# A change to a kernel

A Trainium2 kernel in Tile for eight cores. Each change is traced through the code before it is run; then its result is given, and at the end why.

## The inputs

From the reference program:

~~~python
D_MODEL = 2048
BATCH = 1
SEQ = 256
DEPTH = 2
N_MEM = 256
NUM_MIXERS = 2
N_A = (DEPTH + 1) // 2
N_B = DEPTH // 2
MIX_WIDTH = (3 * D_MODEL) // 4
XA_HEADS = 4
XA_WIDTH = D_MODEL - MIX_WIDTH
XA_DIM = XA_WIDTH // XA_HEADS
HGRN_HEAD_DIM = 128
HGRN_HEADS = MIX_WIDTH // HGRN_HEAD_DIM
GLA_HEADS = 4
GLA_KEY_WIDTH = MIX_WIDTH // 2
GLA_DK = GLA_KEY_WIDTH // GLA_HEADS
GLA_DV = MIX_WIDTH // GLA_HEADS
GLA_GATE_RANK = 16
GLA_GATE_NORMALIZER = 16.0
CHUNK = 64
D_FF = ((8 * D_MODEL // 3 + 255) // 256) * 256
EPS = 1e-6
HGRN_IN = 4 * MIX_WIDTH + XA_WIDTH
GLA_IN = 2 * GLA_KEY_WIDTH + 2 * MIX_WIDTH + GLA_GATE_RANK + XA_WIDTH
kernel_name = "hgrn2_gla_interleaved_memxattn_trunk"
_drawn_inputs = setup_float32
def setup_float32(seed: int = 0) -> dict:
    key = jax.random.key(0)
    ks = jax.random.split(key, 20)
    f32 = jnp.float32
    def nrm(k, shape, scale):
        return jax.random.normal(k, shape, f32) * scale
    def gain(k, shape):
        return 1.0 + 0.02 * jax.random.normal(k, shape, f32)
    return {
        "x": jax.random.normal(ks[0], (BATCH, SEQ, D_MODEL), f32),
        "mem": jax.random.normal(ks[1], (BATCH, N_MEM, D_MODEL), f32),
        "norm_mix": gain(ks[2], (DEPTH, D_MODEL)),
        "norm_ffn": gain(ks[3], (DEPTH, D_MODEL)),
        "norm_mem": gain(ks[4], (D_MODEL,)),
        "norm_final": gain(ks[5], (D_MODEL,)),
        "hgrn_w_in": nrm(ks[6], (N_A, D_MODEL, HGRN_IN), D_MODEL ** -0.5),
        "hgrn_lb_logits": nrm(ks[7], (N_A, MIX_WIDTH), 0.5),
        "hgrn_onorm": gain(ks[8], (N_A, HGRN_HEAD_DIM)),
        "gla_w_in": nrm(ks[9], (N_B, D_MODEL, GLA_IN), D_MODEL ** -0.5),
        "gla_w_gk": nrm(ks[10], (N_B, GLA_GATE_RANK, GLA_KEY_WIDTH), GLA_GATE_RANK ** -0.5),
        "gla_b_gk": nrm(ks[11], (N_B, GLA_KEY_WIDTH), 0.01),
        "gla_onorm": gain(ks[12], (N_B, GLA_DV)),
        "w_mem_kv": nrm(ks[13], (DEPTH, D_MODEL, 2 * XA_WIDTH), D_MODEL ** -0.5),
        "w_out": nrm(ks[14], (DEPTH, D_MODEL, D_MODEL), D_MODEL ** -0.5),
        "w_gate_up": nrm(ks[15], (DEPTH, D_MODEL, 2 * D_FF), D_MODEL ** -0.5),
        "w_down": nrm(ks[16], (DEPTH, D_FF, D_MODEL), D_FF ** -0.5),
    }
def setup_float32(seed=0):
    import zlib
    import numpy as np
    out = dict(_drawn_inputs(seed))
    spreads = {}
    factors = {'norm_ffn': 2.727,
     'norm_mem': 8.0,
     'norm_final': 7.528,
     'hgrn_onorm': 4.132,
     'gla_b_gk': 25.355,
     'gla_onorm': 40.937}
    for name, (base, spread) in spreads.items():
        noise = np.random.default_rng([zlib.crc32(name.encode()), seed]).standard_normal(out[name].shape)
        drawn = base * np.exp(spread * noise) if base else spread * noise
        out[name] = __import__('jax').numpy.asarray(drawn.astype(out[name].dtype))
    for name, factor in factors.items():
        out[name] = (out[name] * factor).astype(out[name].dtype)
    return out
def setup_inputs():
    return {k: jnp.asarray(v).astype(jnp.bfloat16) for k, v in setup_float32(0).items()}
~~~

## The kernel

This version passes the check below. Parts that the changes do not touch are left out, as marked.

~~~python
import concourse.bass as bass
from concourse import mybir
from concourse.masks import make_identity
BF = mybir.dt.bfloat16
F32 = mybir.dt.float32
ALU = mybir.AluOpType
AF = mybir.ActivationFunctionType
AX = mybir.AxisListType.X
D = 2048
T = 128
KT = 16
MIXW = 1536
FF = 704
EPS = 1e-6
ALL = [list(range(8))]
PIECE = 1024
HOP = 140
class Op:
    def __init__(self, eng, name, fn, args, kw):
        self.eng, self.fn, self.args, self.kw, self.ready = eng, fn, args, kw, None
        if "out" in kw:
            outs, rest = [kw["out"]], list(args)
# ... lines 23 to 25 left out
        for k, v in kw.items():
            if k == "accum_out":
                outs.append(v)
            elif k != "out" and hasattr(v, "tensor"):
                src.append(v)
        self.outs, self.src = [span(a) for a in outs], [span(a) for a in src]
# ... lines 32 to 34 left out
        if eng == "PE":
            self.cols = n * (2 if name == "matmul" and kw["rhs"].dtype == F32 else 1)
            self.cost = max(32, self.cols) * 0.515
            if any(h == 1 << 30 for _, _, h in self.src):
                self.cost = max(self.cost, 106)
        elif eng == "DVE":
            self.cost = (130 if name == "scalar_tensor_tensor" else 62) + n * (0.53 if name in ("tensor_scalar_max",) else 2.0 if name == "tensor_tensor_scan" else 1.06)
        elif eng == "ACT":
            fixed = [187 if hasattr(kw.get("bias"), "tensor") else 0, 144 if hasattr(kw.get("scale"), "tensor") else 0,
                     94 if name == "activation" else 51]
# ... lines 45 to 47 left out
def span(a):
    name, sz = a.tensor.name, 4 if a.dtype == F32 else 2
    if not isinstance(a.offset, int):
        return name, 0, 1 << 30
    lo = a.offset % a.ap[0][0] if a.ap[0][0] else a.offset
    return name, lo * sz, (lo + sum(st * (n - 1) for st, n in a.ap[1:]) + 1) * sz
class Token:
    count = 0
    def __init__(self):
        Token.count += 1
        self.tensor, self.name = self, f"token{Token.count}"
class Eng:
    def __init__(self, obj, eng):
        self.obj, self.eng = obj, eng
    def __getattr__(self, name):
        fn = getattr(self.obj, name)
        return lambda *a, **k: Op(self.eng, name, fn, a, k)
class Alloc:
    def __init__(self, tag, shape, name, dt=F32, reserve=0):
        self.tag, self.shape, self.name, self.dt, self.reserve = tag, shape, name, dt, reserve
class Sched:
    def __init__(self, psum):
        self.psum, self.live, self.freed = psum, {t: 0 for t in psum}, {t: [0] for t in psum}
        self.tag, self.free_at, self.wr, self.rd, self.ev, self.th, self.n = {}, {}, {}, {}, {}, [], 0
        self.free_at["DMA"], self.now = 1000, 0
        self.depth = 1060 * 1024
        self.cols, self.sent, self.wait = {}, {}, {}
    def load(self, o, n, small):
        t0 = max(self.free_at["DMA"], self.now + 1300)
        t = t0 + n / 333 * (2 if small else 1)
        self.free_at["DMA"] = t
        nm, lo, hi = span(o)
        self.wr.setdefault(nm, []).append((lo, hi, t + 900, "DMA"))
    def fire(self, name):
        self.ev[name] = self.now
    def spawn(self, prio, gen):
        self.n += 1
        th = {"p": prio, "n": self.n, "g": gen, "t": self.now, "x": None}
        self.step(th, None, True)
    def release(self, ap):
        nm = ap.tensor.name
        tag = self.tag.pop(nm)
        self.live[tag] -= 1
        self.freed[tag].append(max([r[2] for r in self.rd.get(nm, [])] + [r[2] for r in self.wr.get(nm, [])] + [0]))
    def step(self, th, val, first=False):
        try:
            x = next(th["g"]) if first else th["g"].send(val)
        except StopIteration:
            if not first:
                self.th.remove(th)
            return
        th["x"] = x
        if first:
            self.th.append(th)
    def ready(self, op, t):
        for nm, lo, hi in op.src:
            for a, b, e, g in self.wr.get(nm, ()):
                if a < hi and lo < b:
                    t = max(t, e + (HOP if g != op.eng else 0))
        for nm, lo, hi in op.outs:
            for rec in (self.wr, self.rd):
                for a, b, e, g in rec.get(nm, ()):
                    if a < hi and lo < b and g != op.eng:
                        t = max(t, e + HOP)
        return t
    def issue(self, th, op, t):
        self.now = t
        if op.eng == "PE":
            w = int(t // 3413)
            gap, o = t - self.free_at.get("PE", 0), op.args[0]
            if gap > 1000 and hasattr(op, "spare"):
                for i in range(int((gap - 300) * 0.6 / 66)):
                    self.warm(op.spare, False)
                    self.cols[w] = self.cols.get(w, 0) + 128
            elif gap > 1000 and op.kw.get("start") and o.dtype == F32 and len(o.shape) == 2 and o.shape[-1] >= 128:
                for i in range(int((gap - 300) * 0.6 / 66)):
                    self.warm(o[:, 0:128], True)
                    for j in range(3):
                        self.cols[w - j] = self.cols.get(w - j, 0) + (128 if (w - j) * 3413 < t - i * 110 < (w - j + 1) * 3413 else 0)
# ... lines 127 to 131 left out
        for rec, lst in ((self.rd, op.src), (self.wr, op.outs)):
            for nm, lo, hi in lst:
                old = rec.setdefault(nm, [])
                old[:] = [r for r in old if not (lo <= r[0] and r[1] <= hi)][-40:]
                old.append((lo, hi, e, op.eng))
        if op.eng == "POOL" and hasattr(op, "send"):
            nm, lo, hi = op.send
            i = self.sent[nm] = self.sent.get(nm, -1) + 1
            d = t + 60 + self.wait.get(nm.split("_")[0] + str(i), 1000)
            self.free_at["DMA"] = max(self.free_at["DMA"], d) + op.dur
            for rec in self.wr.values():
                rec[:] = [r[:2] + (r[2] + op.dur, "DMA") if r[3] == "DMA" and r[2] > d + 900 else r for r in rec]
            self.wr[nm] = [(0, 1 << 30, d + op.dur + 430 - HOP, "RDMA")]
        r = op.fn(*op.args, **op.kw)
        th["t"] = t
        self.step(th, r)
    def run(self):
        while self.th:
            cand = []
            for th in self.th:
                x = th["x"]
                if isinstance(x, str):
                    if x in self.ev:
                        cand.append((max(th["t"], self.ev[x]), th, None))
                elif isinstance(x, Alloc):
                    if self.live[x.tag] + x.reserve < self.psum[x.tag][1]:
                        cand.append((th["t"], th, None))
# ... lines 159 to 162 left out
            assert cand, [(t["x"] if isinstance(t["x"], str) else vars(t["x"]).get("name", "?")) for t in self.th]
            t, th, eng = min(cand, key=lambda c: (c[2] is not None, c[0], c[1]["p"]))
            x = th["x"]
            if isinstance(x, str):
                th["t"] = t
                self.now = max(t, self.now) if False else t
                self.step(th, None)
            elif isinstance(x, Alloc):
                pool, k = self.psum[x.tag]
                ap = pool.tile(x.shape, x.dt, name=x.name, tag=x.tag) if pool else Token()
# ... lines 173 to 178 left out
            else:
                best, slack = (t, th), 40 + (x.cost / 2 if eng != "PE" else 0)
                for c in cand:
                    if c[2] == eng and c[0] <= t + slack and c[1]["p"] < best[1]["p"]:
                        best = (c[0], c[1])
                t, th = best
# ... lines 185 to 190 left out
def input_shard_spec():
    return {}
def kernel(tc, ins, outs):
    nc = tc.nc
# ... lines 195 to 204 left out
    with ExitStack() as es:
        cst = es.enter_context(tc.tile_pool(name="cst", bufs=1))
        wp = es.enter_context(tc.tile_pool(name="wp", bufs=1))
        rp = es.enter_context(tc.tile_pool(name="rp", bufs=1))
        ap_ = es.enter_context(tc.tile_pool(name="act", bufs=1))
        pmm = es.enter_context(tc.tile_pool(name="pmm", bufs=5, space=bass.MemoryType.PSUM))
        psm = es.enter_context(tc.tile_pool(name="psm", bufs=3, space=bass.MemoryType.PSUM))
        wdmas = []
        def wdma(o, i):
# ... lines 214 to 220 left out
            for d, z in reversed(wdmas):
                tot += z
                if tot > S.depth and d is not ins_:
                    tc.add_manual_dep(ins_.ins, d.ins.name,
                                      mybir.DependencyInfo(mybir.DependencyClass.Sync, mybir.DependencyReason.DATA),
                                      reason="bounded prefetch queue")
                    break
            return ins_
        def act_t(shape, dt, tag, bufs=1):
            return ap_.tile(shape, dt, name=tag, tag=tag, bufs=bufs)
        WAIT = {'Q00': 1123, 'X10': 2694, 'X00': 443, 'P00': 533, 'Q01': 799, 'P10': 2549, 'Q10': 370, 'P01': 1700, 'Q02': 1300, 'X01': 1300, 'X11': 2300, 'KVB0': 1200, 'Q11': 1800, 'P02': 750, 'Q03': 600, 'P11': 700, 'Q12': 370, 'P03': 370, 'Q04': 370, 'X02': 868, 'X12': 540, 'Q13': 370}
        S = Sched({"mm": (pmm, 5), "sm": (psm, 3), "fx": (None, 2)})
        S.wait = WAIT
        mm = Eng(nc.tensor, "PE").matmul
        tr = Eng(nc.tensor, "PE").transpose
        V, A, G = Eng(nc.vector, "DVE"), Eng(nc.scalar, "ACT"), Eng(nc.gpsimd, "POOL")
        def after(ns, op):
            op.late = ns
            return op
        def bc(ap, axis, n):
            u = ap.unsqueeze(axis)
            s = list(u.shape)
            s[axis] = n
            return u.to_broadcast(s)
        xh = []
        for h in range(2):
            t = wp.tile([128, D], BF, name=f"x{h}", tag=f"gu{h}")
# ... lines 248 to 254 left out
        vec = cst.tile([33, 128], BF, name="vec")
# ... lines 256 to 260 left out
        vec2 = cst.tile([12, 128], BF, name="vec2")
        nc.gpsimd.memset(vec2[:], 0.0)
        xo = cst.tile([128, 2, 256], BF, name="xo")
# ... lines 264 to 272 left out
        idf = cst.tile([128, 128], F32, name="idf")
        make_identity(nc, idf[:])
        idb = cst.tile([128, 128], BF, name="idb")
        nc.vector.tensor_copy(idb[:], idf[:])
        onf = cst.tile([128, 128], F32, name="onf")
        nc.gpsimd.memset(onf[:], 1.0)
        onb = cst.tile([128, 128], BF, name="onb")
        nc.gpsimd.memset(onb[:], 1.0)
        epst = cst.tile([128, 1], F32, name="epst")
        nc.gpsimd.memset(epst[:], EPS)
        one1 = cst.tile([128, 1], F32, name="one1")
        nc.gpsimd.memset(one1[:], 1.0)
        reg = cst.tile([128, 8], BF, name="reg")
        nc.gpsimd.memset(reg[:], 0.0)
        reg2 = cst.tile([128, 1], BF, name="reg2")
        nc.vector.tensor_copy(reg2[:], reg[:, bass.ds(par, 1)])
        regp = psm.tile([128, 512], F32, name="regp", tag="sm")
        nc.tensor.matmul(regp[0:8, 0:1], lhsT=reg[:], rhs=reg[:, bass.ds(part, 1)], start=True, stop=True)
        S.warm = lambda o, first: nc.tensor.matmul(o, lhsT=idb[:, 0:o.shape[0]], rhs=onb[:], start=first, stop=first,
                                                   skip_group_check=not first)
        msk = cst.tile([128, 128], F32, name="msk")
        nc.gpsimd.memset(msk[:], 1.0)
        nc.gpsimd.affine_select(out=msk[:], in_=msk[:], compare_op=ALU.is_ge, fill=0.0, base=0,
                                pattern=[[1, 128]], channel_multiplier=-1)
        w0 = {}
        def W(o, i):
            op = Op("SP", "load", wdma, (o, i), {})
            op.src, op.outs, op.cost = [], [], 0
            op.ready = S.free_at["DMA"] - 3200
            return op
        def now(gen):
            try:
                while True:
                    op = next(gen)
                    op.fn(*op.args)
                    if len(wdmas) > 12 and small:
                        o_, i_ = small.pop()
                        nc.sync.dma_start(out=o_, in_=i_)
                        S.load(o_, 40000, False)
            except StopIteration as e:
                return e.value
        def load_win(key, tag, col, width, src, splits=2):
            parts = []
            n = KT // splits
            for s in range(splits):
                t = wp.tile([128, n, width], BF, name=f"{key}_{s}", tag=tag[s] if isinstance(tag, tuple) else f"{tag}_{s}")
                m = min(n, PIECE // width)
                for q in range(0, n, m):
                    q1 = min(q + m, n)
                    yield W(t[:, q:q1], src[(s * n + q) * 128:(s * n + q1) * 128, col].rearrange("(k p) c -> p k c", p=128))
                parts.append(t)
            f = lambda k, lo, hi: parts[k // n][:, k % n, lo:hi]
            f.parts = parts
            return f
        hin = ins["hgrn_w_in"][0]
        c0 = nc.sync.snap(pid * 128 + head * 128)
        def load_w0(nm, off):
            w0[nm] = now(load_win("w0" + nm, "win" + nm, bass.ds(c0 + off, 256), 256, hin))
        load_w0("f", MIXW)
        load_w0("q", 0)
        load_w0("i", 2 * MIXW)
        memr = wp.tile([64, D], BF, name="memr", tag="gu2")
        pair = nc.sync.snap(pid // 4)
        for c_ in range(2):
            cs = slice(c_ * 1024, c_ * 1024 + 1024)
            wdma(memr[:, cs], ins["mem"][0, bass.ds((pid % 4) * 64, 64), cs])
        wk0 = wp.tile([128, KT, 256], BF, name="wk0", tag="dn1")
        memT = wp.tile([128, KT, 64], BF, name="memT", tag="dnx")
        memf = wp.tile([128, KT, 64], F32, name="memf", tag="gu7")
        mscr = wp.tile([64, D], BF, name="mscr", tag="gu3")
        memL = wp.tile([128, KT, 64], BF, name="memL", tag="gu4")
        def load_mat(o, src, col):
            for k0 in range(0, KT, 4):
                yield W(o[:, k0:k0 + 4], src[k0 * 128:(k0 + 4) * 128, col].rearrange("(k p) c -> p k c", p=128))
        wk, wv = [lambda k, lo: wk0[:, k, lo:lo + 128]], []
        def load_kv(l):
            kv = ins["w_mem_kv"][l]
            if l == 0:
                yield from load_mat(wk0, kv, bass.ds(pair * 256, 256))
            else:
                f = yield from load_win("wk1", ("gu0", "gu1"), bass.ds(pair * 256, 256), 256, kv)
                wk.append(lambda k, lo: f(k, lo, lo + 128))
            g = yield from load_win(f"wv{l}", ("gu5", "gu6") if l == 0 else ("gu2", "gu3"), bass.ds(pair * 256 + 512, 256), 256, kv)
            wv.append(lambda k, lo: g(k, lo, lo + 128))
        now(load_kv(0))
        w0["x"] = now(load_win("w0x", "winx", bass.ds(head * 128 + 4 * MIXW, 128), 128, hin))
        load_w0("g", 3 * MIXW)
        vc = cst.tile([128, 33], F32, name="vc")
        vc2 = cst.tile([128, 12], F32, name="vc2")
        def vecs():
            ps = yield Alloc("sm", [128, 512], "pvec")
            pv_ = ps.bitcast(BF)[:, 0:33]
            yield tr(pv_, vec[:], idb[0:33, 0:33])
            yield V.tensor_copy(vc[:], pv_)
            S.release(ps)
            S.fire("vc")
        def rs_from_tok(ss_tok, tag, bufs=2, rt=None, n=128, late=0):
            lt = act_t([128, 1], F32, tag + "l")
            yield A.activation(lt[0:n], ss_tok, AF.Ln, bias=epst[0:n], scale=1.0 / D)
            if rt is None:
                rt = act_t([128, 1], F32, tag + "r", bufs)[0:n]
            yield A.activation(rt, lt[0:n], AF.Exp, scale=-0.5)
            dg = act_t([128, 128], F32, "dg", 2)
            yield V.tensor_scalar_mul(dg[0:n, 0:n], idf[0:n, 0:n], rt)
            pb = yield Alloc("sm", [128, 128], "prs")
            yield after(late, mm(pb[:, 0:n], lhsT=onf[0:n, :], rhs=dg[0:n, 0:n], start=True, stop=True))
            rb = act_t([128, n], F32, tag + "b", bufs)
            yield V.tensor_copy(rb[:], pb[:, 0:n])
            S.release(pb)
            return rt, rb
        def gain_T(src, col, hi, lo, done, pr):
            n = [0]
            def low(ps0, ps, g):
                tf = act_t([128, 8, T], F32, "asrc", 2)
                ks = slice(g * 8, g * 8 + 8)
                for k in range(8):
                    yield A.activation(tf[:, k], ps[:, k], AF.Copy, scale=vc[:, col + g * 8 + k:col + g * 8 + k + 1])
                S.release(ps0)
                yield G.tensor_tensor(lo[:, ks, :], tf[:], hi[:, ks, :], ALU.subtract)
                n[0] += 1
                if n[0] == 2:
                    S.fire(done + "lo")
            yield "vc"
            for g in range(2):
                ps0 = yield Alloc("mm", [128, 512], "pT")
                ps = ps0.bitcast(BF).rearrange("p (k t) -> p k t", t=T)
                for k in range(8):
                    yield tr(ps[:, k, :], src[:, (g * 8 + k) * 128:(g * 8 + k + 1) * 128], idb[:])
                ks = slice(g * 8, g * 8 + 8)
                yield V.tensor_tensor(hi[:, ks, :], ps, bc(vc[:, col + g * 8:col + g * 8 + 8], 2, T), ALU.mult)
                S.spawn(pr, low(ps0, ps, g))
            S.fire(done)
        xT, rt0, rb0, hres = [None] * 2, [None] * 2, [None] * 2, [None] * 2
        rt0t = cst.tile([128, 2], F32, name="rt0t")
        xT2 = wp.tile([128, 2, KT, T], BF, name="xT2", tag="dn0")
        xL2 = wp.tile([128, 2, KT, T], BF, name="xL2", tag="wo")
        def xrs(h):
            ss = act_t([128, 1], F32, f"ssx{h}")
            yield A.activation(xL2[:, h].rearrange("p k t -> p (k t)"), xh[h][:], AF.Square, accum_out=ss[:])
            S.fire(f"xsq{h}")
            rt0[h], rb0[h] = yield from rs_from_tok(ss[:], f"rs{h}", rt=rt0t[:, h:h + 1])
            S.fire(f"rs0{h}")
        def xprep(h):
            xT[h] = xT2[:, h]
            yield f"xsq{h}"
            yield from gain_T(xh[h], 0, xT[h], xL2[:, h], f"xT{h}", 12)
        def late():
# ... lines 420 to 436 left out
        P_, Q_, X_ = [], [], []
        for h in range(2):
            P_.append(rp.tile([128, 8, 2, T], BF, name=f"P{h}"))
            Q_.append(rp.tile([128, 8, 258], BF, name=f"Q{h}"))
            X_.append(rp.tile([128, 8, T], BF, name=f"X{h}"))
        KVB = rp.tile([128, 8, 2, 128], BF, name="KVB")
        cc = es.enter_context(tc.collective(replica_groups=ALL, sems=23, shared_outs=[t[:] for t in P_ + Q_ + X_ + [KVB]]))
        sems = list(cc.sems)
        def send(dst, src, repeat=None, rearrange=None):
            s = sems.pop(0)
            op = Op("POOL", "send", lambda d, x: cc.remote_dma_broadcast_einops(d, x, remote_sem=s, repeat=repeat,
                                                                                 rearrange=rearrange), (dst, src), {})
            n = 2 * 128 * 8 if repeat else 2 * 128
            for d in src.shape[1:]:
                n *= d
            op.outs, op.cost, op.send, op.dur = [], 60, span(dst), n / 360
            inc = yield op
            return s, inc, dst
        def recv(tk):
            op = Op("POOL", "recv", lambda d: cc.wait_inc(tk[0], tk[1], acquire=[d]), (tk[2],), {})
            op.src, op.cost = list(op.outs), 60
            yield op
        KT0 = act_t([128, 256], F32, "KT0")
        KT1 = act_t([128, 256], BF, "KT1")
        Vt1 = act_t([128, 2, 128], BF, "Vt1")
        nc.gpsimd.memset(Vt1[:, :, 0:64], 0.0)
        V0t = act_t([128, 2, 128], BF, "kvm")
        km = act_t([128, 258], BF, "km")
        nc.gpsimd.memset(km[:, 256:258], 0.0)
        mrs = [None, None]
        def mem_rs():
            yield "xT1"
            ss = act_t([128, 1], F32, "ssm")
            yield A.activation(mscr[:], memr[:], AF.Square, accum_out=ss[0:64])
            mrs[:] = yield from rs_from_tok(ss[0:64], "rm", 1, n=64)
            S.fire("mrs")
        def mem_prep():
            yield "vc"
            yield "xT1"
            ps0 = yield Alloc("mm", [128, 512], "mT")
            ps = ps0.bitcast(BF).rearrange("p (k t) -> p k t", t=64)
            for k in range(KT):
                yield tr(ps[:, k, :], memr[:, k * 128:(k + 1) * 128], idb[0:64, 0:64])
            S.fire("memr")
            yield V.tensor_tensor(memf[:], ps, bc(vc[:, 16:32], 2, 64), ALU.mult)
            S.release(ps0)
            yield A.copy(memT[:], memf[:])
            S.fire("memT")
            yield V.tensor_tensor(memL[:], memf[:], memT[:], ALU.subtract)
            S.fire("memTlo")
        def mem_kv(l):
            mt = memT
            if l == 1:
                yield "xq0"
                yield "kvw0"
                mt = wp.tile([128, KT, 64], BF, name="memT1", tag="winx_0")
                yield G.tensor_copy(mt[:], memT[:])
                S.fire("memT1")
            yield "memT" if l == 0 else "wkv1"
            kp = yield Alloc("mm", [128, 2, 64], f"kp{l}")
            if l == 0:
                vp = yield Alloc("mm", [128, 2, 64], "vp0")
            def prod(ps, w, m, first, last):
                for u in range(2):
                    for k in range(KT):
                        yield after(2500 if l == 1 and first and u == k == 0 else 0, mm(ps[:, u], lhsT=w(k, u * 128), rhs=m[:, k, :], start=first and u == 0 and k == 0,
                                 stop=last and k == KT - 1, skip_group_check=True))
            yield from prod(kp, wk[l], mt, True, l == 1)
            if l == 0:
                yield from prod(vp, wv[l], memT, True, True)
                yield "memTlo"
                yield from prod(kp, wk[l], memL, False, True)
                S.fire("kvw0")
            yield "mrs"
            rb2 = bc(mrs[1][:], 1, 2)
            two = lambda ap: ap.rearrange("p (u t) -> p u t", u=2)
            if l == 0:
                kf = act_t([128, 128], F32, "htmp")
                yield V.tensor_tensor(two(kf[:]), kp[:], rb2, ALU.mult)
                yield V.tensor_copy(km[:, 0:128], kf[:])
                yield V.tensor_tensor(km[:, 128:256], kf[:], km[:, 0:128], ALU.subtract)
                S.release(kp)
                tkk = yield from send(Q_[0][:], km[:], repeat="R p f -> S p R f")
                vm = act_t([128, 128], BF, "vm")
                yield V.tensor_tensor(two(vm[:]), vp[:], rb2, ALU.mult)
                S.release(vp)
                tkv = yield from send(X_[1][:], vm[:], repeat="R p f -> S p R f")
                tks = [tkk, tkv]
            else:
                kvm = act_t([128, 2, 128], BF, "kvm")
                yield V.tensor_tensor(two(kvm[:, 0]), kp[:], rb2, ALU.mult)
                S.release(kp)
                vp = yield Alloc("mm", [128, 2, 64], "vp1")
                yield from prod(vp, wv[l], mt, True, True)
                S.fire("kvw1")
                yield V.tensor_tensor(two(kvm[:, 1]), vp[:], rb2, ALU.mult)
                S.release(vp)
                tks = [(yield from send(KVB[:], kvm[:], repeat="R p a f -> S p R a f"))]
            S.fire(f"kvs{l}")
            yield from recv(tks[0])
            quart = lambda ap: ap.rearrange("p (q c) -> p q c", c=64)
            vf = act_t([128, 2, T], BF, "xPT", 1)[:].rearrange("p m t -> p (m t)") if l == 0 else \
                act_t([128, 258], BF, "km")[:, 0:256]
            if l == 0:
                src = lambda o: Q_[0][:, bass.ds(pairv, 4), bass.ds(subv + o, 64)]
                yield V.tensor_tensor(quart(KT0[:]), src(0), src(128), ALU.add)
                S.fire("kv0")
                yield from recv(tks[1])
                yield V.tensor_copy(quart(vf), X_[1][:, bass.ds(pairv, 4), bass.ds(subv, 64)])
            else:
                kvb = KVB[:].rearrange("p r a f -> p r (a f)")
                src = lambda o: kvb[:, bass.ds(pairv, 4), bass.ds(subv + o, 64)]
                yield V.tensor_copy(quart(KT1[:]), src(0))
                S.fire("kv1")
                yield V.tensor_copy(quart(vf), src(128))
            p0 = yield Alloc("sm", [128, 512], "pvT")
            pv_ = p0.bitcast(BF)[:, 0:256].rearrange("p (m d) -> p m d", m=2)
            for m in range(2):
                yield tr(pv_[:, m], vf[:, m * 128:m * 128 + 128], idb[:])
            if l == 0:
                yield V.tensor_copy(V0t[:], pv_)
            else:
                yield V.tensor_copy(Vt1[:, :, 64:128], pv_[:, :, bass.ds(par * 64, 64)])
            S.release(p0)
            S.fire(f"vt{l}")
        def xatt(l, qT, rt, K, vl, lo, dst):
            yield f"kv{l}"
            sc = yield Alloc("sm", [128, 256], "xsc")
            yield mm(sc[:], lhsT=qT[:], rhs=K[:], start=True, stop=True)
            s1 = act_t([128, 1], F32, "xsc1", 2)
            yield V.tensor_scalar_mul(s1[:], rt, 128.0 ** -0.5)
            mx = act_t([128, 1], F32, "xmx", 2)
            yield V.reduce_max(mx[:], sc[:], axis=AX)
            nb = act_t([128, 1], F32, "xnb", 2)
            yield V.tensor_scalar(nb[:], mx[:], s1[:], -1.0, ALU.mult, ALU.mult)
            Pt = act_t([128, 256], BF, "xP", 1)
            sm = act_t([128, 1], F32, "xsm", 2)
            yield A.activation(Pt[:], sc[:], AF.Exp, bias=nb[:], scale=s1[:], accum_out=sm[:])
            S.release(sc)
            ri = act_t([128, 1], F32, "xri", 2)
            yield V.reciprocal(ri[:], sm[:])
            Pn = act_t([128, 256], BF, "xPn", 1)
            yield V.tensor_scalar_mul(Pn[:], Pt[:], ri[:])
            pp0 = yield Alloc("sm", [128, 512], "xpT")
            pp = pp0.bitcast(BF)[:, 0:256].rearrange("p (m t) -> p m t", t=T)
            for m in range(2):
                yield tr(pp[:, m, :], Pn[:, m * 128:(m + 1) * 128], idb[:])
            PT = act_t([128, 2, T], BF, "xPT", 1)
            yield V.tensor_copy(PT[:], pp)
            S.release(pp0)
            yield f"vt{l}"
            op = yield Alloc("sm", [128, T], "xo")
            for m in range(2):
                yield mm(op[:], lhsT=vl(m), rhs=PT[:, m, :], start=m == 0, stop=m == 1)
            yield A.copy(dst, op[lo:128, :])
            S.release(op)
        def refs(c, nsub):
            return c[:].rearrange("p e (i s) -> p e i s", s=T // nsub)[:, :, :, T // nsub // 2 - 1]
        def decay_k(c, kk, np_, ne, nsub, scl):
            r = refs(c, nsub)
            ks = act_t([np_, ne, nsub, T], BF, "gks")
            for e in range(ne):
                dk = act_t([np_, nsub, T], F32, "gdk")
                for i in range(nsub):
                    yield V.tensor_scalar(dk[:, i], c[:, e], r[:, e, i:i + 1], 60.0 / scl, ALU.subtract, ALU.min)
                yield A.activation(dk[:], dk[:], AF.Exp, scale=scl)
                yield V.tensor_tensor(ks[:, e], dk[:], bc(kk[:, e], 1, nsub), ALU.mult)
            return ks
        def decay_q(c, np_, ne, nsub, scl):
            L = T // nsub
            dq = act_t([np_, ne, T], F32, "gdq")
            yield V.tensor_tensor(dq[:].rearrange("p e (i s) -> p e i s", s=L),
                                  c[:].rearrange("p e (i s) -> p e i s", s=L), bc(refs(c, nsub), 3, L), ALU.subtract)
            yield A.activation(dq[:], dq[:], AF.Exp, scale=-scl)
            return dq
        def decay_state_k(c, kk, np_, ne, scl):
            ncl = act_t([np_, ne], F32, "gncl")
            yield V.tensor_scalar_mul(ncl[:], c[:, :, T - 1], -scl)
            ed = act_t([np_, ne, T], F32, "ged")
            for e in range(ne):
                yield A.activation(ed[:, e], c[:, e], AF.Exp, scale=scl, bias=ncl[:, e:e + 1])
            kd = act_t([np_, ne, T], BF, "gkd")
            yield V.tensor_tensor(kd[:], ed[:], kk[:], ALU.mult)
            return kd
        def decay_inter_q(c, qs, np_, ne, scl):
            ei = act_t([np_, ne, T], F32, "ged")
            yield A.activation(ei[:], c[:], AF.Exp, scale=-scl)
            qi = act_t([np_, ne, T], BF, "gqi")
            yield V.tensor_tensor(qi[:], qs[:], ei[:], ALU.mult)
            return qi
        def softplus_neg(xc, n):
            yield A.activation(xc, xc, AF.Exp, scale=-1.0)
            yield A.activation(xc, xc, AF.Ln, bias=one1[0:n, :])
        def silu_parts(x, xc):
            yield from softplus_neg(xc[:], 128)
            yield A.activation(xc[:], xc[:], AF.Exp, scale=-1.0)
        def clamp_x(ps, rb, n, tag):
            xs = act_t([128, n, T], F32, tag + "x", 2)
            yield V.tensor_tensor(xs[:], ps, bc(rb[:], 1, n), ALU.mult)
            xc = act_t([128, n, T], F32, tag + "c", BUFC.get(tag, 2))
            yield V.tensor_scalar_max(xc[:], xs[:], -40.0)
            return xs, xc
        BUFC = {}
        S0, S1 = [None], [None]
# ... lines 641 to 656 left out
        def evac0(h, nm, ps):
            yield f"rs0{h}"
            if nm == "f":
# ... lines 660 to 662 left out
                pr0[h]["f"] = xc
            elif nm == "i":
                v = act_t([128, 256], BF, "v", 2)
                yield A.activation(v[:], ps[:].rearrange("p a t -> p (a t)"), AF.Copy, scale=rt0[h])
# ... lines 667 to 671 left out
        def state0(kd, v):
# ... lines 673 to 680 left out
            for e in range(2):
                yield mm(sp_[:, e], lhsT=kdt[:, e], rhs=v[:, e * 128:(e + 1) * 128], start=True, stop=True)
            St = act_t([128, 2, T], BF, "S0")
            yield V.tensor_copy(St[:], sp_[:])
# ... lines 685 to 687 left out
        def gate0(h):
            yield f"g0{h}"
            if h == 1:
                yield "hgrn00"
            xg, sg = pr0[h]["g"]
            yield from silu_parts(xg, sg)
            gg = act_t([128, 2, T], F32, "gg")
            yield V.scalar_tensor_tensor(gg[:], xg[:], vc[:, 32:33], sg[:], ALU.mult, ALU.mult)
            pr0[h]["gg"] = gg
            S.fire(f"gg0{h}")
        def qsilu0(h):
            yield f"q0{h}"
            xq, sq_ = pr0[h]["q"]
            yield from silu_parts(xq, sq_)
            yield V.tensor_tensor(xq[:], xq[:], sq_[:], ALU.mult)
            pr0[h]["qs"] = xq
            S.fire(f"qs0{h}")
        def hgrn(h, ysend):
# ... lines 706 to 708 left out
            P = pr0[h]
# ... lines 710 to 730 left out
            for e in range(2):
                for i in range(4):
                    yield mm(sT[:, e, i * 32:(i + 1) * 32], lhsT=ks[:, e, i, :], rhs=qp[:, e, i * 32:(i + 1) * 32],
                             start=True, stop=True)
            AT = act_t([128, 2, T], BF, "AT")
            yield V.tensor_tensor(AT[:], sT[:], bc(msk[:], 1, 2), ALU.mult)
# ... lines 737 to 744 left out
            for e in range(2):
                yield mm(o[:, e], lhsT=v[:, e * 128:(e + 1) * 128], rhs=AT[:, e], start=True, stop=h == 0)
                if h == 1:
                    yield mm(o[:, e], lhsT=S0[0][:, e], rhs=qi[:, e], start=False, stop=True)
            sq = act_t([128, 2, T], BF, "sq", 2)
            yield A.activation(sq[:], o[:], AF.Square)
# ... lines 751 to 757 left out
            sb = yield Alloc("sm", [128, 2, T], "ssb")
            yield mm(sb[:], lhsT=onb[:], rhs=sq[:], start=True, stop=True)
            rr = act_t([128, 2, T], F32, "grr")
            yield A.activation(rr[:], sb[:], AF.Ln, bias=epst[:], scale=1.0 / 128)
# ... lines 762 to 769 left out
        def xatt0():
# ... lines 771 to 775 left out
            for k in range(KT):
                ks = slice(k * T, k * T + T)
                yield mm(ps[:], lhsT=w0["x"](k, 0, 128), rhs=xTd[:, ks], start=k == 0, stop=False)
                yield mm(ps[:], lhsT=w0["x"](k, 0, 128), rhs=xLd[:, ks], start=False, stop=k == KT - 1)
            S.fire("xq0")
            qT = act_t([128, T], F32, "xq0T")
# ... lines 782 to 790 left out
        def in1(h):
# ... lines 792 to 794 left out
            P = pr1[h]
            def tile(ps, nm, lo, hi):
                for k in range(KT):
                    yield mm(ps, lhsT=w[nm](k, lo, hi), rhs=hT(k), start=k == 0, stop=k == KT - 1)
            def query():
                yield "w1x"
                X = yield Alloc("mm", [128, T], f"X1{h}", reserve=1)
                yield from tile(X[:], "x", 0, 128)
                S.fire(f"x1i{h}")
                S.spawn(3 + h, evac1(h, "x", X))
# ... lines 805 to 825 left out
        def evac1(h, nm, ps):
            yield f"rs10{h}"
            P, rb, rt = pr1[h], st[h]["rb"], st[h]["rt"]
            if nm == "k":
                P["kk"] = t = act_t([96, 2, T], F32, "kk", 2)
                yield V.tensor_tensor(t[:], ps[:], bc(rb[0:96, :], 1, 2), ALU.mult)
            elif nm == "q":
                P["qs"] = t = act_t([96, 2, T], F32, "qx", 2)
                yield V.scalar_tensor_tensor(t[:], ps[:], 192.0 ** -0.5, bc(rb[0:96, :], 1, 2), ALU.mult, ALU.mult)
            elif nm == "v":
                vs = act_t([128, 384], BF, "v1s")
                yield A.activation(vs[:], ps[:], AF.Copy, scale=rt)
# ... lines 838 to 841 left out
                yield V.tensor_copy(v[:, 192:384], vs[:, bass.ds((1 - par) * 192, 192)])
            elif nm == "g":
                yield f"glow{h}"
                P["gx"] = yield from clamp_x(ps[:], rb, 2, "g")
            else:
                P["xqT"] = t = act_t([128, T], BF, "xqT", 2)
                yield A.copy(t[:], ps[:])
            if ps is not None:
                S.release(ps)
            S.fire(f"{nm}e1{h}")
        def gate1(h):
            yield f"ge1{h}"
            if h == 1:
                yield "gla10"
            P = pr1[h]
            xs, sg = P["gx"]
            yield from silu_parts(xs, sg)
            gg = act_t([128, 2, T], F32, "gg")
            for e in range(2):
                yield V.scalar_tensor_tensor(gg[:, e], xs[:, e], vc2[:, 10 + e:11 + e], sg[:, e], ALU.mult, ALU.mult)
            P["gg"] = gg
            S.fire(f"gg1{h}")
        def state1(kd, v):
# ... lines 865 to 872 left out
            for e in range(2):
                sp_ = yield Alloc("sm", [96, 384], "pS1")
                yield mm(sp_[:], lhsT=kdt[:, e], rhs=v[:], start=True, stop=True)
                yield V.tensor_copy(St[:, e], sp_[:])
                S.release(sp_)
            S1[0] = St
            S.fire("S1")
        def gla(h, ysend):
# ... lines 881 to 889 left out
            for j in range(2):
                yield mm(gk[:, j], lhsT=wgk[:, j * 96:(j + 1) * 96], rhs=gl[:], start=True, stop=True)
            sp = act_t([96, 2, T], F32, "fc", 2)
            for j in range(2):
# ... lines 894 to 916 left out
            AT = act_t([128, 2, T], BF, "AT")[:, 0]
# ... lines 918 to 926 left out
            for j in range(3):
                yield mm(o[:, j], lhsT=v[:, j * 128:(j + 1) * 128], rhs=AT, start=True, stop=h == 0)
                if h == 1:
                    for e in range(2):
                        yield mm(o[:, j], lhsT=S1[0][:, e, j * 128:(j + 1) * 128], rhs=qi[:, e], start=False, stop=e == 1)
            sq = act_t([128, 3, T], BF, "sq", 2)
            yield A.activation(sq[:], o[:], AF.Square)
# ... lines 934 to 949 left out
        def xatt1(h):
            yield f"xe1{h}"
            if h == 1:
                yield "xatt10"
            yield from xatt(1, pr1[h]["xqT"], st[h]["rt"], KT1, lambda m: Vt1[:, m, :], 64, ys[h][64:128, 1, :])
            S.fire(f"xatt1{h}")
            yield f"gla1{h}"
            tky[h] = yield from send(P_[h][:], ys[h][:], repeat="R p a t -> S p R a t")
            S.fire(f"y1{h}")
        st = [{}, {}]
        def put_ss(msg, p):
            yield V.tensor_copy(msg[:, 256:257], p)
            yield V.tensor_tensor(msg[:, 257:258], p, msg[:, 256:257], ALU.subtract)
# ... lines 963 to 982 left out
        def load_out0():
            w = ins["w_out"][0]
            t = wp.tile([128, 16, 256], BF, name="wo0", tag="wo")
            for k0 in range(0, 16, 4):
                yield W(t[:, k0:k0 + 4], w[k0 * 128:(k0 + 4) * 128, own].rearrange("(k p) c -> p k c", p=128))
            return t
        def out0(h):
            yield "late"
# ... lines 991 to 999 left out
            for a in range(2):
                cs = slice(a * 128, a * 128 + 128)
                for hd in range(4):
                    yield mm(ps[:, a], lhsT=wo0[:, 12 + hd, cs], rhs=X_[0][:, 2 * hd + h, :],
                             start=a == 0 and hd == 0, stop=False, skip_group_check=True)
            yield from recv(tky[h])
            for a in range(2):
                cs = slice(a * 128, a * 128 + 128)
                for hd in range(12):
                    j, m = hd // 3, hd % 3
                    R, e = (2 * j, m) if m < 2 else (2 * j + 1, 1)
                    op = after(3000 if h and a == hd == 0 else 0,
                               mm(ps[:, a], lhsT=wo0[:, hd, cs], rhs=P_[h][:, R, e, :], start=False, stop=hd == 11,
                                  skip_group_check=True))
                    op.spare = ps4[:, 3]
                    yield op
# ... lines 1016 to 1020 left out
        def load_out1():
            w = ins["w_out"][1]
            yr = w[0:1536, own].rearrange("(r q) c -> q r c", q=192)
            t = wp.tile([128, 2, 8, 256], BF, name="wo1", tag="wo")
            for r0 in (0, 4):
                rs_ = slice(r0, r0 + 4)
                yield W(t[:, 0, rs_], yr[0:128, rs_])
                yield W(t[0:64, 1, rs_], yr[128:192, rs_])
                yield W(t[64:128, 1, rs_], w[1536 + r0 * 64:1536 + (r0 + 4) * 64, own].rearrange("(r p) c -> p r c", p=64))
            return t
        def out1(h):
            yield "wo1"
# ... lines 1033 to 1035 left out
            for a in range(2):
                cs = slice(a * 128, a * 128 + 128)
                for r in range(8):
                    for e in range(2):
                        yield after(3000 if h and a == r == e == 0 else 0,
                                    mm(ps[:, a], lhsT=wo1[:, e, r, cs], rhs=P_[h][:, r, e, :],
                                       start=r == 0 and e == 0, stop=r == 7 and e == 1))
            hn = hres[h]
            yield V.tensor_tensor(hn[:], ps[:], hn[:], ALU.add)
            S.release(ps)
            yield from h_exchange(h, hn, 4, "f1")
        def load_gu(l, free=()):
# ... lines 1048 to 1050 left out
            for s in range(8):
# ... lines 1052 to 1054 left out
                t = wp.tile([128, 2, 2 * FF], BF, name=f"gu{l}_{s}", tag=f"gu{s}")
# ... lines 1056 to 1062 left out
        at2 = [cst.tile([128, 2, T], BF, name=f"at2_{h}") for h in range(2)]
# ... lines 1064 to 1066 left out
        def load_dnx0():
            nonlocal dnx
            dnx = wp.tile([128, D], BF, name="dnx", tag="dnx")
            nc.gpsimd.memset(dnx[64:128, :], 0.0)
            yield W(dnx[0:64, :], ins["w_down"][0][bass.ds(pid * FF + 640, 64), :])
        def load_dn(l):
            w = ins["w_down"][l]
            tl = []
            for s in range(4):
                if s % 2 == 0:
                    tt = wp.tile([128, 2, 5, 512], BF, name=f"dn{l}_{s}", tag=f"dn{s // 2}")
# ... lines 1078 to 1087 left out
        BANKS = [[0, 128, 768, 896], [256, 384, 1024, 1152], [512, 640, 1280]]
        def gu(l, h):
# ... lines 1090 to 1092 left out
            st[h]["at"] = [None] * 3
            by_k = l == 0 and h == 0
            bk = [None] * 3
            def one(b, k):
                for j, lo in enumerate(BANKS[b]):
                    yield mm(bk[b][:, j, :], lhsT=w(k, lo), rhs=hT(k),
                             start=k == 0 and j == 0, stop=k == KT - 1, skip_group_check=True)
            if by_k:
                for b in range(3):
# ... lines 1102 to 1139 left out
        def dn(l, h):
# ... lines 1141 to 1148 left out
            def part(s, k0, k1):
                for k in range(k0, k1):
                    for j in range(4):
                        col = s * 512 + j * 128
                        if last:
                            col = (s % 2) * 1024 + j * 256 + (s // 2) * 128
                        lh = w[col // 512][:, k, col % 512:col % 512 + 128] if k < 5 else dnx[:, col:col + 128]
                        yield mm(ps[s][:, j], lhsT=lh, rhs=at[k // 2][:, k % 2, :], start=k == 0 and j == 0, stop=k == 5,
                                 skip_group_check=True)
            def copy(s):
                if last:
                    dst = src[:].rearrange("p s a t -> p (s a) t")[:, s * 4:s * 4 + 4]
                else:
                    dst = src[:, 2 * s:2 * s + 2].rearrange("p s a t -> p (s a) t")
                yield (A.copy(dst, ps[s][:]) if s % 2 == 0 else V.tensor_copy(dst, ps[s][:]))
                S.release(ps[s])
                left[0] -= 1
                if last and left[0] == 2:
                    S.fire(f"dnc_a{l}")
                if left[0] == 0:
                    S.fire(f"dnc{l}{h}")
# ... lines 1170 to 1187 left out
            S.fire(f"dn{l}{h}")
            if not last:
                yield f"dnc{l}{h}"
                S.spawn(2 + h if l == 0 else 20, reduce(l, h, src))
# ... lines 1192 to 1212 left out
        def reduce(l, h, src):
            tk = yield from send(P_[h][:], src[:], rearrange="R p S a t -> S p R a t")
            yield from recv(tk)
            ht = act_t([128, 2, T], F32, "htmp")
            yield V.reduce_sum(ht[:].rearrange("p a t -> p (a t)"), P_[h][:].rearrange("p r a t -> p (a t) r"), axis=AX)
            yield V.tensor_tensor(ht[:], ht[:], bc(st[h]["rb"][:], 1, 2), ALU.mult)
            hn = hres[h]
            yield V.tensor_tensor(hn[:], ht[:], hn[:], ALU.add)
            if l == 0:
                yield from h_exchange(h, hn, 2, "10")
            else:
                yield from final(h, hn)
        def final(h, hn):
# ... lines 1226 to 1228 left out
            for a in range(2):
                yield mm(pt[:, a * 128:(a + 1) * 128], lhsT=hn[:, a], rhs=dgain[:, a], start=True, stop=True)
            for a in range(2):
                yield mm(pt[:, 256:257], lhsT=sq[:, a], rhs=onb[:, 0:1], start=a == 0, stop=a == 1)
# ... lines 1233 to 1244 left out
            fo = wp.tile([128, 8, 256], BF, name=f"fo{h}", tag=f"gu{h}")
# ... lines 1246 to 1252 left out
        gl = cst.tile([128, T], BF, name="gl")
        nc.gpsimd.memset(gl[:], 0.0)
        wgk = cst.tile([128, 192], BF, name="wgk")
        nc.gpsimd.memset(wgk[:], 0.0)
        dgain = cst.tile([128, 2, 128], F32, name="dgain")
# ... lines 1258 to 1261 left out
        def loader():
            nonlocal wo0, wo1
            yield "xT1lo"
            yield from load_gu(0, ((2, "memr"), (3, "wo0"), (4, "kvw0")))
            yield "in01"
            yield "memT1"
# ... lines 1268 to 1281 left out
            yield "gue01"
            yield from load_kv(1)
            S.fire("wkv1")
            yield "dn01"
# ... lines 1286 to 1294 left out
        def load_wo0():
            nonlocal wo0
            yield "xq0"
            wo0 = yield from load_out0()
            S.fire("wo0")
# ... lines 1300 to 1324 left out
        E = mybir.EngineType
# ... lines 1326 to 1328 left out
~~~

## The check

Each version is built for the chip and then run in the instruction-level simulator with its race detector on. The run must end, and the outputs must be finite and agree with the reference within bounds. A version can fail by a data race, a semaphore race, a deadlock, NaN or inf, wrong values, a read of memory that it has not written, or a refusal by the build. The simulator fills memory that was never written with NaN and refuses most reads of bytes that still belong to an earlier tile. Tile gives a tile its slot at its first write; tiles of one tag take their slots in the order in which the code first writes them, while other ready work may be reordered; a deadlock over slots is found when the kernel is built. The race detector takes semaphore waits and drains, with what follows from them, as order. Queue order serves between TensorE's matmuls and transposes, except in the row-tile case below; on another engine it does not order a compute instruction's write after an earlier compute instruction's read, whatever the distance. It also counts as data races, when nothing orders them, two engines on one PSUM bank and 32-partition quadrant, reads included; two matmuls from different row tiles of one tiling mode into one bank and quadrant; and two Pool instructions in which different Q7 cores both read or both write the same 16 partitions, the cores being counted from each operand's start partition. A wait on an engine's compute instruction covers its earlier compute instructions. Most reads of SBUF or PSUM bytes last written under another tensor's name are refused, padding included.

## Change 1, to the kernel above

~~~diff
--- before.py
+++ after.py
@@ -345,18 +345,21 @@
             for k0 in range(0, KT, 4):
                 yield W(o[:, k0:k0 + 4], src[k0 * 128:(k0 + 4) * 128, col].rearrange("(k p) c -> p k c", p=128))
         wk, wv = [lambda k, lo: wk0[:, k, lo:lo + 128]], []
-        def load_kv(l):
+        def load_kv(l, k=True, v=True):
             kv = ins["w_mem_kv"][l]
-            if l == 0:
+            if k and l == 0:
                 yield from load_mat(wk0, kv, bass.ds(pair * 256, 256))
-            else:
+            elif k:
                 f = yield from load_win("wk1", ("gu0", "gu1"), bass.ds(pair * 256, 256), 256, kv)
                 wk.append(lambda k, lo: f(k, lo, lo + 128))
+            if not v:
+                return
             g = yield from load_win(f"wv{l}", ("gu5", "gu6") if l == 0 else ("gu2", "gu3"), bass.ds(pair * 256 + 512, 256), 256, kv)
             wv.append(lambda k, lo: g(k, lo, lo + 128))
-        now(load_kv(0))
+        now(load_kv(0, v=False))
+        load_w0("g", 3 * MIXW)
         w0["x"] = now(load_win("w0x", "winx", bass.ds(head * 128 + 4 * MIXW, 128), 128, hin))
-        load_w0("g", 3 * MIXW)
+        now(load_kv(0, k=False))
         vc = cst.tile([128, 33], F32, name="vc")
         vc2 = cst.tile([128, 12], F32, name="vc2")
         def vecs():
@@ -494,8 +497,6 @@
                 S.fire("memT1")
             yield "memT" if l == 0 else "wkv1"
             kp = yield Alloc("mm", [128, 2, 64], f"kp{l}")
-            if l == 0:
-                vp = yield Alloc("mm", [128, 2, 64], "vp0")
             def prod(ps, w, m, first, last):
                 for u in range(2):
                     for k in range(KT):
@@ -503,10 +504,8 @@
                                  stop=last and k == KT - 1, skip_group_check=True))
             yield from prod(kp, wk[l], mt, True, l == 1)
             if l == 0:
-                yield from prod(vp, wv[l], memT, True, True)
                 yield "memTlo"
                 yield from prod(kp, wk[l], memL, False, True)
-                S.fire("kvw0")
             yield "mrs"
             rb2 = bc(mrs[1][:], 1, 2)
             two = lambda ap: ap.rearrange("p (u t) -> p u t", u=2)
@@ -517,6 +516,9 @@
                 yield V.tensor_tensor(km[:, 128:256], kf[:], km[:, 0:128], ALU.subtract)
                 S.release(kp)
                 tkk = yield from send(Q_[0][:], km[:], repeat="R p f -> S p R f")
+                vp = yield Alloc("mm", [128, 2, 64], "vp0")
+                yield from prod(vp, wv[l], memT, True, True)
+                S.fire("kvw0")
                 vm = act_t([128, 128], BF, "vm")
                 yield V.tensor_tensor(two(vm[:]), vp[:], rb2, ALU.mult)
                 S.release(vp)
~~~

### Trace

1. Hunks.
- `load_kv` gains `k=True, v=True`. The prologue load order `wk0, wv0, x, g` becomes `wk0, g, x, wv0` (tags `dn1`, `wing_*`, `winx_*`, `gu5`/`gu6`).
- In `mem_kv`, the early `Alloc("mm", ..., "vp0")` goes.
- The vp product and `S.fire("kvw0")` leave the place around `memTlo`.
- All three reappear after the `Q_[0]` send, before `vm`.

2. Generator paths. `load_kv(0, v=False)` takes `if k and l == 0`, yields the four `load_mat` pieces and returns; `now` catches `StopIteration`. `load_kv(0, k=False)` skips both branches, and `f` is not used on that path. It appends to `wv`, so `wv[0]` exists. `load_kv(1)` keeps both defaults and appends `wk[1]` and `wv[1]`. The lambdas' own parameter `k` shadows the flag. Every index is as before.

3. Do the bounded-prefetch dependencies change? Width 256 gives `m = 1024 // 256 = 4`, so `g` and `wv0` each have 4 pieces of 128 x 4 x 256 x 2 = 262144 bytes. `wk0` has 4 of that size, and `x` (`m = 8`, width 128) has 2. Swapping two four-piece groups leaves the size sequence identical, and `x` keeps its position. The dependency in `wdma` looks backwards only, so such dependencies alone cannot form a cycle. These tags are distinct slots, so first-write order within any tag is unchanged.

4. Is vp's operand still alive when it is used later? It reads `memT` (tag `dnx`) and `wv0` (`gu5`, `gu6`).
- `loader` runs `load_gu(0, ((2, "memr"), (3, "wo0"), (4, "kvw0")))`. Slices 5 and 6 follow slice 4, which has the `kvw0` entry; the body that consumes these entries is partly left out.
- `S.fire("kvw0")` runs only after the last vp matmul (u=1, k=15) has been issued, since `step` resumes the generator after `op.fn`.
- `memL` (`gu4`) was consumed by the earlier kp pass.
- For `memT`, `mem_kv(1)` waits `kvw0`, copies it into `memT1`, then fires `memT1`, for which `loader` waits. The exact call site of `load_dnx0` is left out, but nothing makes `memT1` fire before vp.

5. PSUM accumulation. kp: the first pass has `start` at u=0, k=0 and `last=False`; the second has `first=False` and stops at k=15 with `memL`. vp: `start` only at u=0, k=0. That clears the whole bank's bits, so u=1 overwrites at k=0 and then accumulates, as the Trainium skill's PSUM page describes for groups with disjoint columns. kp and vp are separate tiles, hence separate banks. kp is evacuated twice on DVE, through `kf`, before `S.release(kp)`; vp is asked for afterwards. Tile orders the bank's next matmul after those reads.

6. Can the new Alloc starve? It needs one of five `mm` slots, with kp already returned, so this thread's peak falls from two to one. A deadlock needs five holders that all wait on vp.
- The visible input-phase holders (`pT` in `gain_T`, `mT` in `mem_prep`, `xatt0`'s projection, the evacuations waiting `rs0{h}`) do not wait on `kvw0`, `vt0` or `kvs0`.
- Consumers of V0t sit behind `vt0` and use `sm`.
- `out0` and `gu` come later; their Alloc lines are partly left out. Each `out0` appears to hold one tile, so two of them do not fill five.
- No cycle is shown.

7. Does `kvw0` now wait on itself through `mrs`? `mem_rs` waits only `xT1`, then uses ACT, DVE, a TensorE matmul and an `sm` tile. Its chain contains neither `kvw0` nor `memT1`. The send of `km` is Pool work with no wait on vp. So `kvw0` fires, only later.

8. Remote order. The sends remain `Q_[0]` then `X_[1]`, both before `recv(tks[0])`, and each pops its own semaphore; the total is unchanged. Another thread's send may fall between them, but the same trace is built for all cores, so the pops match. Can a later `X_[1]` message overwrite V before the slow core reads it? Layer-0 attention waits `vt0`, fired after the copy from `X_[1]`; `out0` consumes everyone's attention through `X_[0]` before producing a later exchange. That chain is kept.

9. Do values change? kp, vp, `km` and `vm` have the same operands, and the additions within each bank keep their order. `vm` still reads `rb2`, set after `mrs`. `memT` is complete before vp because `memT` was awaited and Tile tracks the read.

10. Weighing. The edits reorder loads and products consistently. The riskiest access is the late vp read of `wv0` and `memT`, whose slots the next weights take; `S.fire("kvw0")` after `prod(vp, ...)` closes it. The remaining doubt is slot pressure in left-out allocation lines. The forecast is a pass.

Verdict before the run: it passes the check (chance of passing: 89 in 100).

### Result

The version deadlocked.

~~~text
concourse.bass_interp.DeadlockException: Deadlock detected!
Tile xPT_864 (needed by I-943, InstTensorCopy from kernel.py::145) is waiting for a slot of tag 'xPT' (without tag= or offset=, a tile's tag is its name) of pool 'act' (bufs=1); all of that tag's slots are held by xPT_931.
Tile wk1_0_1756 (needed by I-1760, InstDMACopy from kernel.py::217) is waiting for a slot of tag 'gu0' of pool 'wp' (bufs=1); all of that tag's slots are held by gu0_0_677.
If the tiles on a line above must be live at the same time, raise bufs= for their tag or give some of them another tag.
Core 0, ins I-945, InstTensorScalarPtr from kernel.py::145 deadlocked waiting for instruction I-943, InstTensorCopy from kernel.py::145 to start in instruction I-945
Core 0, ins I-947, InstMatmult from kernel.py::145 deadlocked waiting for instruction I-943, InstTensorCopy from kernel.py::145 to complete in instruction I-947
Core 0, ins I-953, InstActivation from kernel.py::145 deadlocked waiting for instruct
~~~

## Trying a fix

The message's first line says I-943, a copy into `xPT_864`, waits for the only `xPT` slot, held by `xPT_931`. Two printed places use that tag with one buffer: `vf` in `mem_kv(0)` and `PT` in `xatt`. `vf` is created first, but its first write follows `recv(tks[1])`, while `kv0` has already released `xatt`. Moving `prod(vp, ...)` behind the `Q_[0]` send delays V, so `PT` is written first. `PT` is held until its product with `V0t`, which needs `vf`: a cycle. The `gu0` line is likely a consequence, its readers standing behind attention; the last line is cut. A repair must make `vf`'s write and reads precede `PT`'s write. Waiting for `vt0` before the `xpT` Alloc does so without more SBUF or a held `sm` bank. Layer 1's `vf` uses `km`, so it lacks this cycle.

~~~diff
--- before.py
+++ after.py
@@ -580,4 +580,5 @@
             Pn = act_t([128, 256], BF, "xPn", 1)
             yield V.tensor_scalar_mul(Pn[:], Pt[:], ri[:])
+            yield f"vt{l}"
             pp0 = yield Alloc("sm", [128, 512], "xpT")
             pp = pp0.bitcast(BF)[:, 0:256].rearrange("p (m t) -> p m t", t=T)
@@ -587,5 +588,4 @@
             yield V.tensor_copy(PT[:], pp)
             S.release(pp0)
-            yield f"vt{l}"
             op = yield Alloc("sm", [128, T], "xo")
             for m in range(2):
~~~

`vt0` fires after the copy into `V0t` is issued, so `vf` is always written and transposed before `PT` takes the slot. `mem_kv` waits for nothing that the same layer's `xatt` produces after this point, and `sc` is already released, so the new wait holds no `sm` bank. No tile or byte is added. The `gu0` wait should clear with attention; a separate slot-order fault in left-out lines is the main remaining risk, judged small. Chance of passing: 88 in 100.

The patched version passed the check.

The run confirms that the slot cycle is gone and that the `gu0` wait went with it; the patched version was not run on a chip. The patch cures the fault and keeps all of the change. In layer 0 the code now writes the `Pn` transposes and the `PT` copy after those that wait for V's arrival. In layer 1, where this cycle is absent and K and V come in one message, it writes them after the copy into `Vt1`. The try's "must" is too strong: a separate tag for `vf` would also end this cycle. The call of `xatt` for layer 0 stands in left-out lines; that its product reads `V0t` is inferred from the names, while its wait for `vt0` is printed.

## Why change 1 failed

The rule that decides the case is part of the stated check: a slot is given at a tile's first write, not at the `tile()` call. So creating `vf` before `S.fire("kv0")` reserves nothing.

Before the change, vp was computed before the K send. That version passed, so there `vf` was written first. Only modelled timing protected it. Besides the later vp product, hunk 1's load order moves `wv0` back by six pieces; which of the two moves would suffice alone was not run.

On a chip. The build stops while the instructions are being ordered, so no program exists and nothing reaches a chip.

The trace in hindsight. Step 6 went wrong. It asked only about PSUM slots, dismissed SBUF with "Consumers of V0t sit behind `vt0` and use `sm`", and ended with "No cycle is shown". In `xatt` only the final matmuls and the copy of their result stood behind `vt0`; the copy into `PT` stood before it. The `vf` line printed in `mem_kv` names the same single-buffer tag. The patched version makes step 6's sentence true of `PT` as well.

Step 3 rightly found the size sequence the same, but did not ask what follows from `wv0` itself moving behind `g` and `x`. Its "first-write order within any tag is unchanged" holds of the load tags; the order within `xPT` changed. Step 7 treated "only later" as harmless. Step 10 named the `wv0` and `memT` slots as riskiest and saw doubt only in left-out allocations.

Step 5 also misreads two points. `kp` is read once, into `kf`; `km` is made from `kf`. And `vp` is asked for after `S.release(kp)`, so separate banks do not follow.

To carry over. When a change delays what a consumer waits for, list every tag, in SBUF or PSUM, whose tiles the consumer first writes before its wait and still holds across it. Then check that the delayed work either gets its slot of that tag first or finds another one free.
